# A change to a kernel

A Trainium2 kernel in Tile. Each change is traced through the code before it is run; then its result is given, and at the end why.

## The inputs

From the reference program:

~~~python
D_MODEL = 1024
BATCH = 1
SEQ = 256
DEPTH = 2
N_A_LAYERS = DEPTH // 2
N_B_LAYERS = DEPTH - N_A_LAYERS
HEAD_DIM = 64
SB_HEADS = D_MODEL // HEAD_DIM
NSA_HEADS = D_MODEL // HEAD_DIM
NSA_KV_GROUPS = 4
NSA_HPG = NSA_HEADS // NSA_KV_GROUPS
CMP_LEN = 32
CMP_STRIDE = 16
CMP_HIDDEN = 256
SEL_LEN = 64
SEL_TOPK = 16
WINDOW = 512
D_FF = 4 * D_MODEL
ROPE_THETA = 500000.0
ROT_DIM = HEAD_DIM // 4
Q_BLOCK = 128
NORM_EPS = 1e-5
NEG = -1e30
FORCED_SCORE = 1e6
kernel_name = "yoco_stickbreaking_nsa_hybrid"
_drawn_inputs = setup_inputs
def setup_inputs(seed: int = 0) -> dict:
    key = jax.random.key(seed)
    ks = jax.random.split(key, 16)
    f32 = jnp.float32
    def w(k, shape, fan_in):
        return jax.random.normal(k, shape, f32) * fan_in ** -0.5
    x = jax.random.normal(ks[0], (BATCH, SEQ, D_MODEL), f32)
    norm_gain = 1.0 + 0.02 * jax.random.normal(ks[1], (DEPTH, 2, D_MODEL), f32)
    sb_w_qkv = w(ks[2], (N_A_LAYERS, D_MODEL, 3 * SB_HEADS * HEAD_DIM), D_MODEL)
    sb_w_o = w(ks[3], (N_A_LAYERS, SB_HEADS * HEAD_DIM, D_MODEL), SB_HEADS * HEAD_DIM)
    kv_norm = 1.0 + 0.02 * jax.random.normal(ks[4], (D_MODEL,), f32)
    nsa_w_kv = w(ks[5], (D_MODEL, 3 * 2 * NSA_KV_GROUPS * HEAD_DIM), D_MODEL)
    cmp_pos = 0.1 * jax.random.normal(ks[6], (2, CMP_LEN, HEAD_DIM), f32)
    cmp_w1 = w(ks[7], (2, CMP_LEN * HEAD_DIM, CMP_HIDDEN), CMP_LEN * HEAD_DIM)
    cmp_w2 = w(ks[8], (2, CMP_HIDDEN, HEAD_DIM), CMP_HIDDEN)
    nsa_w_q = w(ks[9], (N_B_LAYERS, D_MODEL, NSA_HEADS * HEAD_DIM + 3 * NSA_HEADS), D_MODEL)
    nsa_gate_b = 0.1 * jax.random.normal(ks[10], (N_B_LAYERS, 3 * NSA_HEADS), f32)
    nsa_w_o = w(ks[11], (N_B_LAYERS, NSA_HEADS * HEAD_DIM, D_MODEL), NSA_HEADS * HEAD_DIM)
    mlp_w1 = w(ks[12], (DEPTH, D_MODEL, D_FF), D_MODEL)
    mlp_w2 = w(ks[13], (DEPTH, D_FF, D_MODEL), D_FF)
    final_norm = 1.0 + 0.02 * jax.random.normal(ks[14], (D_MODEL,), f32)
    return {"x": x, "norm_gain": norm_gain, "sb_w_qkv": sb_w_qkv, "sb_w_o": sb_w_o,
            "kv_norm": kv_norm, "nsa_w_kv": nsa_w_kv, "cmp_pos": cmp_pos, "cmp_w1": cmp_w1,
            "cmp_w2": cmp_w2, "nsa_w_q": nsa_w_q, "nsa_gate_b": nsa_gate_b, "nsa_w_o": nsa_w_o,
            "mlp_w1": mlp_w1, "mlp_w2": mlp_w2, "final_norm": final_norm}
def setup_inputs(seed=0):
    import zlib
    import numpy as np
    out = dict(_drawn_inputs(seed))
    spreads = {}
    factors = {'kv_norm': 8.0, 'cmp_pos': 3.185, 'nsa_gate_b': 6.347, 'final_norm': 2.868}
    for name, (base, spread) in spreads.items():
        noise = np.random.default_rng([zlib.crc32(name.encode()), seed]).standard_normal(out[name].shape)
        drawn = base * np.exp(spread * noise) if base else spread * noise
        out[name] = __import__('jax').numpy.asarray(drawn.astype(out[name].dtype))
    for name, factor in factors.items():
        out[name] = (out[name] * factor).astype(out[name].dtype)
    return out
~~~

## The kernel

This version passes the check below. Parts that the changes do not touch are left out, as marked.

~~~python
from contextlib import ExitStack
import concourse.bass as bass
import concourse.tile as tile
from concourse import mybir
from concourse._compat import with_exitstack
F32 = mybir.dt.float32
F32R = mybir.dt.float32r
BF16 = mybir.dt.bfloat16
AF = mybir.ActivationFunctionType
OP = mybir.AluOpType
AX = mybir.AxisListType
P = 128
D = 1024
T = 2
NK = D // P
NH = 16
DH = 64
NP = NH // 2
NG = 4
NC = 15
DFF = 4096
NFC = 16
NGN = 6
NV = 4
EPS = 1e-5
NEG = -1e30
GELU_C = 2.0 * 0.7978845608028654
FEWER = tuple(range(2, 14))
C_ID, C_CA, C_CAP, C_ANY, C_COS, C_SIN, C_BLK, C_PW, C_END = (
    0, 128, 256, 640, 642, 674, 706, 710, 711)
SEG = P + 1
ROW = 3 * SEG
INS = (
# ... lines 34 to 38 left out
NSA = (
# ... lines 40 to 54 left out
def hybrid_kernel(ctx, tc, x, xca, xcb, eye, gcols, gfin, wqk, wva, wvb, wo0, wkv, wq, wg, rot, wo1, w1, w2, cw1, cw2, cpos, gate_b, cmask, consts, out):
    nc = tc.nc
    cp = ctx.enter_context(tc.tile_pool(name="cp", bufs=1))
    wp = ctx.enter_context(tc.tile_pool(name="wp", bufs=3))
    sp = ctx.enter_context(tc.tile_pool(name="sp", bufs=2))
    ps = ctx.enter_context(tc.tile_pool(name="ps", bufs=4, space=bass.MemoryType.PSUM))
    nc.scalar.preload_act_table_set("natural_log_exp_and_others")
    def f32(a):
        return a.bitcast(F32)
    def big(shape, dt, name):
        return cp.tile(shape, dt, tag="e", name=name, bufs=3)
    def pair(shape, name):
        return cp.tile([P, 2, *shape], F32R, tag="x", name=name, bufs=2)
    def bank(name, dt=F32):
        return ps.tile([P, 512], dt, tag="a", name=name, bufs=4)
    def bank2(name):
        return ps.tile([P, 512], F32, tag="z", name=name, bufs=4)
    stream = []
    def feed(src, n, plain=False):
        stream.append((src, n, plain))
        return len(stream) - 1
    made, raws = [], {}
    ahead = [0]
    cur, at = [-1], [0, 0]
    mixed = {}
    sums = []
    def fetch():
        while ahead[0] < len(stream) and stream[ahead[0]][2]:
            ahead[0] += 1
        if ahead[0] < len(stream):
            j = ahead[0]
            src, n, _ = stream[j]
            raws[j] = big([P, n], F32, "raw") if j == NV - 1 else wp.tile([P, n], F32, tag="raw", name="raw", bufs=4)
            if j in mixed:
                nc.sync.dma_start(raws[j][:, 0:1536], src[:, 512:2048])
            elif j >= NV:
                nc.sync.dma_start(raws[j], src)
            ahead[0] += 1
    def v_load(j, a, b):
        q = 2 * j + a // D
        src = wva[4 * j + a // 512] if q < 3 else wvb[q - 3]
        nc.sync.dma_start(raws[j][:, a:b], src)
    pinned = [False]
    def dve(ins):
        if pinned[0]:
            tc.keep_in_program_order(ins)
    def cast(dh, dl, src, r):
        nc.scalar.copy(dh[:, r], src[:, r])
        dve(nc.vector.tensor_sub(dl[:, r], src[:, r], f32(dh[:, r])))
    owed = []
    def split(pin=False):
        j, c = at
        src, n, plain = stream[j]
        if plain:
            made.append([wp.tile([P, n], F32, tag=f"w{a}", name="wc", bufs=3) for a in "hl"])
            for a in range(2):
                nc.sync.dma_start(made[j][a], src[a])
            at[:] = (j + 1, 0)
            return
        if c == 0:
            made.append((wp.tile([P, n], F32R, tag="wh", name="wh", bufs=3),
                         wp.tile([P, n], F32R, tag="wl", name="wl", bufs=3)))
        if j in mixed:
            h, lo = made[j]
            raw = raws[j]
            tx, th, tl = mixed[j]
            t = tx.rearrange("p a q -> p (a q)")
            if c == 0:
                cast(h, lo, raw, slice(0, 1536))
                at[:] = (j, 1024)
            else:
                dve(nc.vector.tensor_add(tx[:, 2], tx[:, 1], raw[:, 0:512]))
                dve(nc.vector.tensor_add(tx[:, 3], tx[:, 2], raw[:, 1024:1536]))
                fetch()
                for r in (slice(0, D), slice(D, 2 * D)):
                    owed.append((th, tl, t, r))
                at[:] = (j + 1, 0)
            return
        m = n // 4 if j < 2 else n // 2
        r = slice(c, c + m)
        h, lo = made[j]
        ins = nc.scalar.copy(h[:, r], raws[j][:, r])
        if pin:
            tc.keep_in_program_order(ins)
        dve(nc.vector.tensor_sub(lo[:, r], raws[j][:, r], f32(h[:, r])))
        at[:] = (j, c + m) if c + m < n else (j + 1, 0)
        if c + m == n:
            fetch()
    def pay(k=1):
        for _ in range(min(k, len(owed))):
            cast(*owed.pop(0))
            if len(owed) % 2 == 0 and sums:
                for part in sums.pop(0)():
                    part()
    def W(i, n=None, keep=None):
        while at[0] < i or at[0] == i and n is not None and at[1] < n or at[0] == i and n is None:
            split()
        cur[0] = max(cur[0], i if keep is None else keep)
        return made[i]
    def step(k=1, end=None, pin=False):
        for _ in range(k):
            if at[0] < min(cur[0] + 3, end or len(stream)):
                split(pin)
    i_v = [feed(None, 2 * D) for j in range(NV)]
    i_qk = [feed(wqk[p], 2048) for p in range(NP)]
    i_o0 = [[feed(wo0[n, i], 2048) for n in range(2)] for i in range(2)]
    def feed_mlp(layer):
        wa, wb = [], []
        for c in range(NFC):
            wa.append(feed(w1[layer, c], 2048))
            if 0 < c < NFC - 1:
                wb.append(feed(w2[layer, c - 1], 2048))
        return wa, wb + [feed(w2[layer, c], 2048) for c in (NFC - 2, NFC - 1)]
    i_m = [feed_mlp(0)]
    i_kv, i_c, i_q, i_o1 = [{} for _ in range(3)], [{}, {}], {}, [{}, {}]
    for f, *a in NSA:
        if f == "kv":
            i_kv[a[0]][a[1]] = feed(wkv[a[0], a[1]], 2048)
        elif f == "cw" and a[1] == 0:
            i_c[a[0]] = feed(cw1[a[0]], 2048, True)
        elif f == "q" and a[1] == 0:
            i_q[a[0]] = feed(wq[a[0]], 2048)
        elif f == "o" and a[1] not in i_o1[a[0]]:
            i_o1[a[0]][a[1]] = feed(wo1[a[1], a[0]], 2048)
    i_m.append(feed_mlp(1))
    strict = [False]
    def pe(ins):
        if strict[0]:
            tc.keep_in_program_order(ins)
    def mm3(o, a, b, first, last):
        pe(nc.tensor.matmul(o, a[0], b[0], start=first, stop=False, skip_group_check=True))
        pe(nc.tensor.matmul(o, a[0], b[1], start=False, stop=False, skip_group_check=True))
        pe(nc.tensor.matmul(o, a[1], b[0], start=False, stop=last, skip_group_check=True))
    def mm(o, a, b, first, last):
        pe(nc.tensor.matmul(o, a, b, start=first, stop=last, skip_group_check=True))
    def tr(o, a):
        pe(nc.tensor.transpose(o, a, ident))
    def wide(o, a, xt, k, part, first, last):
        if part == 0:
            mm(o, a[0], xt[2][:, k, :, :], first, False)
        else:
            mm(o[:, 0:T * P], a[1], xt[0][:, k, :], False, last)
    def tok(xt, k, t):
        return xt[0][:, k, t * P:(t + 1) * P], xt[1][:, k, t * P:(t + 1) * P]
    def both(xt, k):
        return xt[0][:, k, :], xt[1][:, k, :]
    def cut(hl, a, b):
        return hl[0][:, a:b], hl[1][:, a:b]
    zero = cp.tile([P, 512], BF16, name="zero")
    nc.vector.memset(zero, 0.0)
    ident = cp.tile([P, P], F32, name="ident")
    hres = [cp.tile([P, D], F32, name=f"hres{t}") for t in range(T)]
    gc = cp.tile([P, NGN * NK], F32, name="gc")
    cst = cp.tile([P, C_END], F32, name="cst")
    cbf = cp.tile([P, 2 * P], BF16, name="cbf")
    ident_b, cam_b = cbf[:, 0:P], cbf[:, P:2 * P]
    ident_r = cp.tile([P, P], F32R, name="ident_r")
    cmb = cp.tile([P, 3 * P], BF16, name="cmb")
    npow = cst[:, C_PW:C_PW + 1]
    def var_of(parts_):
        ss = sp.tile([P, 2], F32, name="ss")
        for i, src in enumerate(parts_):
            sq = sp.tile([P, D], F32, name="sq", tag="y")
            tc.keep_in_program_order(
                nc.scalar.activation(sq[:, 0:src.shape[1]], src, AF.Square, accum_out=ss[:, i:i + 1]))
        v = sp.tile([P, 1], F32, name="v", bufs=4)
        if len(parts_) == 2:
            nc.vector.tensor_add(ss[:, 0:1], ss[:, 0:1], ss[:, 1:2])
        nc.vector.tensor_scalar(v, ss[:, 0:1], 1.0 / D, EPS, op0=OP.mult, op1=OP.add)
        return v
    def rstd_of(*parts_):
        r = sp.tile([P, 1], F32, name="r", bufs=4)
        nc.gpsimd.tensor_tensor(r, var_of(parts_), npow, op=OP.pow)
        return r
    def xt_tr(half, bk=bank2):
        pt = [bk(f"pt{b}").rearrange("p (j q) -> p j q", j=2) for b in range(2)]
        for b in range(2):
            for j in range(2):
                k = 4 * half + 2 * j + b
                for t in range(T):
                    nc.tensor.transpose(pt[b][:, j, t * P:(t + 1) * P], hres[t][:, k * P:(k + 1) * P], ident)
        return pt
    def xt_evac(pt, half, gi, xt):
        for j in range(2):
            for b in range(2):
                k = 4 * half + 2 * j + b
                g = gc[:, gi * NK + k:gi * NK + k + 1]
                nc.scalar.activation(xt[0][:, k, :], pt[b][:, j, :], AF.Copy, scale=g)
                nc.vector.scalar_tensor_tensor(xt[1][:, k, :], pt[b][:, j, :], g, f32(xt[0][:, k, :]),
                                               op0=OP.mult, op1=OP.subtract)
    def xt_tiles(tag):
        xp = cp.tile([P, NK, 2, T * P], F32R, tag="x", name=f"x{tag}", bufs=2)
        return xp[:, :, 0, :], xp[:, :, 1, :], xp
    def o_evac(oT, po, p):
        nc.scalar.copy(oT[0][:, p, :], po[:, 0:T * P])
        nc.vector.tensor_sub(oT[1][:, p, :], po[:, 0:T * P], f32(oT[0][:, p, :]))
    def res(n, t, a, r=None, c=slice(0, 512)):
        hv = hres[t][:, n * 512 + c.start:n * 512 + c.stop]
        a = a[:, c]
        if r is None:
            nc.vector.tensor_add(hv, a, hv)
        else:
            nc.vector.scalar_tensor_tensor(hv, a, r, hv, op0=OP.mult, op1=OP.add)
    def out_proj(oT, idx, hooks):
        acc = [[None, None], [None, None]]
        order = [(0, n, kk) for ks in (range(3), range(3, 4)) for n in range(2) for kk in ks]
        order += [(1, 0, 0), (1, 0, 1), (1, 0, 2), (1, 1, 0), (1, 0, 3), (1, 1, 1), (1, 1, 2), (1, 1, 3)]
        for q, (i, n, kk) in enumerate(order):
# ... lines 263 to 266 left out
            if q in (0, 2, 4, 6, 8, 10, 12, 14):
                step(pin=q >= 7)
            k = 4 * i + kk
            for t in range(T):
# ... lines 271 to 276 left out
    def mlp(layer, gi, xt, mid, late, ap):
        wa, wb = i_m[layer]
        tps = [pair([2 * D], "tp"), ap.tile([P, 2, 2 * D], F32R, name="tq", bufs=1)]
        def sum_up(i):
            j = wb[FEWER[i]]
            src = stream[j][0]
            tx = big([P, 4, 512], F32, "tx")
            parts_ = (lambda: nc.gpsimd.dma_start(tx[:, 0:2], src[:, 0:512][:, None, :].to_broadcast([P, 2, 512])),
                      lambda: nc.gpsimd.dma_start(tx[:, 0:2], src[:, 512:1536].rearrange("p (a q) -> p a q", a=2),
                                                  accum_op=OP.add))
            mixed[j] = tx, tps[i % 2][:, 0], tps[i % 2][:, 1]
            return parts_
        for c in FEWER:
            mixed[wb[c]] = None
        sums[:] = [lambda i=i: sum_up(i) for i in range(len(FEWER))]
        bank_of = {}
        last_few = FEWER[-1]
        plain = ((2, 1, 0, 512), (2, 3, 0, 1536), (4, 0, 0, 512), (4, 2, 0, 1536),
                 (5, 0, 0, 0), (5, 2, 0, 1024), (3, 4, 0, 0), (3, 5, 0, 1024))
        fewer = ((1, 1, 0, 0), (2, 3, 0, 1024), (3, 7, 0, 512), (5, 5, 1, 0),
                 (7, 4, 1, 512), (6, 6, 1, 1024), (4, 2, 1, 1536))
        def product(m, a, kind, o, hT, c, q=slice(0, 512), o_bank=None, first=False):
            w = W(wb[c])
            if kind:
                pay(len(owed))
                w = mixed[wb[c]][1:]
            if o_bank is None:
                first = m not in bank_of
                if first:
                    bank_of[m] = bank(f"acc{m}") if 2 <= m <= 5 else zs[{1: 1, 6: 3, 7: 2}[m]]
                o_bank = bank_of[m]
            mm3(o_bank[:, q], (hT[0][:, a, :], hT[1][:, a, :]), cut(w, o + q.start, o + q.stop), first,
                c == NFC - 1 or c == last_few and m in (1, 6, 7))
        def second(c, hT, part):
            ps_ = fewer if c in FEWER else plain
            for e in (ps_[:4], ps_[4:], ps_[4:6], ps_[6:])[part]:
                product(*e, hT, c)
        zs = []
        def begin(c, keep=None):
            w = W(wa[c], keep=keep)
            pu = [bank2(f"pu{f}") for f in range(2)]
            begun[c] = w, pu
            if c < 2:
                products(c, [(f, k, i) for k in range(NK // 2) for f in range(2) for i in range(2)])
        begun = {}
        parts = {}
        def products(c, ks):
            w, pu = begun[c]
            for j, (f, k, i) in enumerate(ks):
                if j % 16 == 0 and (c or j):
                    step()
                wide(pu[f], cut(w, k * 256 + f * P, k * 256 + (f + 1) * P), xt, k, i, k == 0, k == NK - 1)
                if k == NK - 1 and i:
                    evac(c, f, pu[f])
        def evac(c, f, pu):
            if c not in parts:
                parts[c] = ap.tile([P, 2, 512], F32, name="mr", bufs=1), ap.tile([P, 512], F32, name="mu")
            r, u = parts[c]
            with tc.high_priority(offset=300):
                nc.scalar.copy(r[:, f, :], pu)
            if f:
                dve(nc.vector.tensor_add(u.rearrange("p (f q) -> p f q", f=2), r[:, :, 0:256], r[:, :, 256:512]))
        def hidden(c, between=lambda i: None):
            r, u = parts.pop(c)
            few = c in FEWER
            uv = u.rearrange("p (f q) -> p f q", f=2)
            dve(nc.vector.scalar_tensor_tensor(uv, uv, 0.0, rb[:, None, :].to_broadcast([P, 2, T * P]), op0=OP.max, op1=OP.mult))
            hx = ap.tile([P, 8, P], F32, name="hx")
            nc.scalar.activation(hx[:, 0:4, :].rearrange("p a q -> p (a q)"), u, AF.Square)
            between(0)
            hh = ap.tile([P, 8, P], F32R, name="hh", bufs=3)
            hl = ap.tile([P, 8, P], F32R, name="hl", bufs=3)
            if few:
                dve(nc.vector.tensor_sub(hx[:, 4:6], hx[:, 0:1].to_broadcast([P, 2, P]), hx[:, 1:3]))
                dve(nc.vector.tensor_sub(hx[:, 6], hx[:, 5], hx[:, 1]))
                dve(nc.vector.tensor_add(hx[:, 7], hx[:, 3], hx[:, 6]))
                r = slice(1, 8)
            else:
                dve(nc.vector.tensor_sub(hx[:, 4:6], hx[:, 1:4:2], hx[:, 0:4:2]))
                r = slice(0, 6)
            nc.scalar.copy(hh[:, r], hx[:, r])
            between(1)
            dve(nc.vector.tensor_sub(hl[:, r], hx[:, r], f32(hh[:, r])))
            return hh, hl
        def fold():
            c0, c1 = slice(0, 512), slice(512, 1024)
            y = sp.tile([P, D], F32, name="fold", tag="y")
            u2, u3 = y[:, c0], y[:, c1]
            nc.scalar.copy(u2, bank_of[1])
            nc.vector.tensor_add(hres[1][:, c0], bank_of[1], hres[1][:, c0])
            nc.vector.tensor_add(u2, bank_of[6], u2)
            nc.vector.tensor_sub(u3, u2, bank_of[7])
            nc.vector.tensor_sub(hres[1][:, c1], hres[1][:, c1], u2)
            nc.vector.tensor_add(hres[0][:, c0], hres[0][:, c0], u3)
            nc.vector.tensor_sub(hres[0][:, c1], hres[0][:, c1], u3)
        begin(0)
        pt = xt_tr(1, bank)
        begin(1)
        xt_evac(pt, 1, gi, xt)
        strict[0] = True
        rest = [(f, k, i) for f in range(2) for i in range(2) for k in range(NK // 2, NK)]
        held = []
        rb = ap.tile([P, T * P], F32, name="rb", bufs=1)
        rs_ = [rstd_of(hres[t]) for t in range(T)]
        for two in zip(*[sums.pop(0)() for _ in range(3)]):
            for part in two:
                tc.keep_in_program_order(part())
        products(0, rest)
        products(1, rest[:8])
        pr = bank("pr")
        for t in range(T):
            mm(pr[:, t * P:(t + 1) * P], rs_[t].to_broadcast([P, P]), ident, t == 0, True)
        with tc.high_priority(offset=300):
            nc.scalar.copy(rb, pr[:, 0:T * P])
            first_two = [(0, hidden(0))]
        products(1, rest[8:])
        z1 = begun[1][1]
        with tc.high_priority(offset=300):
            first_two.append((1, hidden(1)))
        begin(2, wb[0])
        z0 = begun[2][1]
        zs += [z0[0], z0[1], z1[0], z1[1]]
        products(2, [(f, k, i) for f in range(2) for i in range(2) for k in range(NK)])
        prev = 2, hidden(2)
        for it in first_two:
            for i in range(2):
                step()
                second(*it, i)
        done = None
        for c in range(3, NFC):
            pinned[0] = c < NFC - 1
            pu = [zs[0], zs[2]] if c == 3 else [zs[0], zs[0]]
            keep = wb[done[0]] if done and done[0] not in FEWER else None
            begun[c] = W(wa[c], keep=keep), pu
            products(c, [(0, k, i) for i in range(2) for k in range(NK)])
            if done:
                step()
                second(*done, 1 if c < NFC - 1 else 2)
            W(wa[c])
            pay(2)
            products(c, [(1, k, i) for i in range(2) for k in range(NK)])
            if c < NFC - 1:
                W(wb[c - 1])
                prev_ = prev
                prev = c, hidden(c, lambda i: step())
                second(*prev_, 0)
                done = prev_
                if c == NFC - 2:
                    late()
            else:
                second(*done, 3)
                held.append(prev)
                prev = c, hidden(c)
                fold()
        pinned[0] = False
        held.append(prev)
        strict[0] = False
        def hook(i, t, n, q, a):
            res(n, t, a, None, q if q.start else slice(0, 512))
            if t == 0 and n == 1:
                res(1, 1, a)
            mid(i, t, n, q)
        whole = slice(0, 512)
        by_n = [(t, n, whole) for n in range(2) for t in range(T)]
        by_t = [(t, n, whole) for t in range(T) for n in range(2)][:-1] + [(1, 1, slice(0, 256)), (1, 1, slice(256, 512))]
        which = {(0, 0): plain[2:4], (0, 1): plain[4:6], (1, 0): plain[0:2], (1, 1): plain[6:8]}
        order = by_t if layer else by_n
        for t, n, q in order[:3]:
            step()
            for e in which[t, n]:
                product(*e, held[0][1], held[0][0], q)
        for i, (t, n, q) in enumerate(order):
            es = which[t, n]
            own = bank2("accq") if q.start else None
            for c, hT in held[i < 3:]:
                for e in es:
                    product(*e, hT, c, q, own if own is not None else bank_of[e[0]], own is not None and c == held[0][0] and e is es[0])
            hook(i, t, n, q, own if own is not None else bank_of[es[0][0]])
    def layer0(ap):
        warm = bank2("warm")
        for i in range(9):
            mm(warm, zero[:, 0:P], zero, True, True)
        xt = xt_tiles("a")
        v = big([P, T, D], F32, "v0")
        pv = [[bank(f"pv{t}{n}") for n in range(2)] for t in range(T)]
        def v_proj(k):
            j, kk = divmod(k, 2)
            for n in range(2):
                w = W(i_v[j], kk * D + (n + 1) * 512)
                if n == 0:
                    step(2 if k > 2 else 1, NV if k < 6 else len(stream))
                for t in range(T):
                    mm3(pv[t][n], tok(xt, k, t), cut(w, kk * D + n * 512, kk * D + (n + 1) * 512),
                        k == 0, k == NK - 1)
        xin = big([P, NK, T * P], F32, "xin")
        def x_load(k, m):
            nc.sync.dma_start(xin[:, k:k + m, :].rearrange("p k q -> p (k q)"), xca[k] if m == 1 else xcb)
        def x_cut(k, m):
            for k in range(k, k + m):
                g = gc[:, k:k + 1]
                if k == 0:
                    nc.vector.tensor_scalar(xt[0][:, k, :], xin[:, k, :], g, None, op0=OP.mult)
                else:
                    nc.scalar.activation(xt[0][:, k, :], xin[:, k, :], AF.Copy, scale=g)
                nc.vector.scalar_tensor_tensor(xt[1][:, k, :], xin[:, k, :], g, f32(xt[0][:, k, :]),
                                               op0=OP.mult, op1=OP.subtract)
        for j in range(NV):
            fetch()
        nc.scalar.dma_start(gc, gcols)
        x_load(0, 1)
# ... lines 487 to 502 left out
        craw = ap.tile([P, 3 * P], F32, name="craw", bufs=1)
# ... lines 504 to 515 left out
        go_on = ap.tile([P, 2 * ROW], BF16, name="go_on", bufs=1)
# ... lines 517 to 522 left out
        rbq = ap.tile([P, 2, T * P], F32, name="rbq", bufs=1)
        pr = bank2("pr")
        for t in range(T):
            mm(pr[:, t * P:(t + 1) * P], rstd[t].to_broadcast([P, P]), ident, t == 0, True)
        nc.vector.tensor_scalar(rbq[:, 0, :], pr[:, 0:T * P], 0.125, None, op0=OP.mult)
        nc.vector.tensor_copy(rbq[:, 1, :], pr[:, 0:T * P])
# ... lines 529 to 535 left out
        def proj(p, hooks={}):
            w = W(i_qk[p])
            qkT = ap.tile([P, 2, T * P], F32, name="qkT", bufs=3)
            for half in range(2):
                qk = bank("qk") if p else bank2("qk")
                for j in range(2 * NK):
                    if j == 0:
                        step()
                    for f in hooks.get(2 * NK * half + j, ()):
                        f()
# ... lines 546 to 548 left out
                lo = ap.tile([P, T * P], F32, name="qlo", bufs=2)
                o = qkT[:, half, :]
                with tc.high_priority(offset=300):
                    nc.scalar.copy(lo, qk[:, T * P:2 * T * P])
                    nc.vector.tensor_add(o, qk[:, 0:T * P], lo)
                    (nc.vector if half else nc.gpsimd).tensor_tensor(o, o, rbq[:, half], op=OP.mult)
            live[p] = qkT
        def scores(p):
# ... lines 557 to 559 left out
            for hd in range(2):
                r = slice(hd * DH, (hd + 1) * DH)
                mm(z[hd][:, 0:256], qT[r, P:2 * P], kT[r, :], True, False)
            for hd in range(2):
                r = slice(hd * DH, (hd + 1) * DH)
                mm(z[hd][:, 256:384], qT[r, 0:P], kT[r, 0:P], False, True)
            e = ap.tile([P, 2 * ROW], F32, name="sbe", bufs=3)
            nc.gpsimd.memset(e.rearrange("p (b c) -> p b c", b=6)[:, :, P:SEG], NEG)
# ... lines 568 to 572 left out
            s = ap.tile([P, 2 * ROW], F32, name="sbs", bufs=2)
            nc.scalar.activation(s, e, AF.Exp)
            nc.scalar.activation(s, s, AF.Ln, bias=1.0)
            nc.vector.tensor_tensor_scan(s[:, ::-1], s[:, ::-1], go_on[:, ::-1], 0.0, OP.add, OP.mult)
            nc.vector.tensor_sub(e, e, s)
            nc.scalar.activation(e, e, AF.Exp)
            live[p] = e
        def turn(p):
            e = live[p]
            at = ap.tile([P, 2, 384], F32, name="sbt")
            for hd in range(2):
                pt = bank2("pa")
                for i, b in enumerate((2, 0, 1)):
                    c = hd * ROW + b * SEG
                    nc.tensor.transpose(pt[:, i * P:(i + 1) * P], e[:, c:c + P], ident)
                with tc.high_priority(offset=300):
                    nc.scalar.copy(at[:, hd, :], pt[:, 0:384])
            live[p] = at
        def values(p):
            a = live.pop(p)
            po = bank2("po") if p >= NP - 3 else bank("po")
            for b in range(2):
                for hd in range(2):
                    r = slice(hd * DH, (hd + 1) * DH)
                    cs = slice(p * P + hd * DH, p * P + (hd + 1) * DH)
                    q = (slice(0, 256), slice(256, 384))[b]
                    mm(po[r, b * P:2 * P], v[:, b, cs], a[:, hd, q], b == 0, b == 1)
            with tc.high_priority(offset=300):
                o_evac(oT, po, p)
        do = {"S": scores, "T": turn, "V": values}
        def inside(n):
            h = {}
            for m, k, f, p in INS:
                if m == n:
                    h.setdefault(k, []).append(lambda f=f, p=p: do[f](p))
            return h
        for n in range(NP):
            proj(n, inside(n))
        xn = xt_tiles("n")
        out_proj(oT, i_o0, {**inside(NP), 15: [lambda: xt_evac(xt_tr(0), 0, 1, xn)]})
        return xn
    def nsa(xk, pt0, ap):
        gbs = ap.tile([P, 48], F32, name="gbs")
        nc.scalar.dma_start(gbs, gate_b.to_broadcast([P, 48]))
        pos = ap.tile([P, 2, 16], F32, name="pos")
        nc.scalar.dma_start(pos, cpos)
        cw2s = ap.tile([P, 2, 2, DH], F32, name="cw2s")
        nc.scalar.dma_start(cw2s, cw2)
        cs = ap.tile([P, 2, T * P], F32, name="cs")
        nc.scalar.dma_start(cs, rot)
        graw = ap.tile([P, NK, 48], F32, name="graw", tag="pT", bufs=2)
        nc.scalar.dma_start(graw, wg)
        wgp = ap.tile([P, NK, 2, 48], F32R, name="wgp", tag="pT", bufs=2)
        nc.scalar.copy(wgp[:, :, 0, :], graw)
        nc.vector.tensor_sub(wgp[:, :, 1, :], graw, f32(wgp[:, :, 0, :]))
        raw = big([P, 2, 4, T * P], F32, "kv0")
        bt0 = big([P, 16, DH], F32, "bt")
        kT = big([P, 2, 2, 2, T * P], F32, "kT")
        rb = ap.tile([P, T * P], F32, name="rb")
        vs = [ap.tile([P, 2, 256], F32, name=f"vs{t}") for t in range(T)]
# ... lines 633 to 636 left out
        def swap_halves(a, b):
            nc.sync.dma_start(b[DH:P], a[0:DH])
            nc.sync.dma_start(b[0:DH], a[DH:P])
        def kv_proj(n, i):
# ... lines 641 to 643 left out
            for kk in range(4):
                if n == 0 and i == 0 and kk == 2:
                    pts.append(xt_tr(1))
                    xt_evac(pts[1], 1, 4, xk)
                if kk % 2 == 0:
                    step()
                k = 4 * i + kk
                if n == 2:
# ... lines 652 to 654 left out
                for c in range(4):
                    o = kk * 512 + c * P
                    mm3(pk[n][c // 2][:, c % 2 * 256:c % 2 * 256 + 256], cut(w, o, o + P), both(xk, k),
                        k == 0 and c % 2 == 0, k == NK - 1)
            if n == 0 and i == 0:
                rstd.extend([rstd_of(hres[t]) for t in range(T)])
            if i == 0:
# ... lines 662 to 665 left out
        def scales():
            pr = bank2("pr")
            for t in range(T):
                mm(pr[:, t * P:(t + 1) * P], rstd[t].to_broadcast([P, P]), ident, t == 0, True)
            nc.scalar.copy(rb, pr[:, 0:T * P])
            for c in range(2):
                nc.vector.tensor_tensor(raw[:, 0, 2 * c:2 * c + 2], pk[0][c].rearrange("p (a q) -> p a q", a=2),
                                        rb[:, None, :].to_broadcast([P, 2, T * P]), op=OP.mult)
            swap_halves(raw[:, 0], raw[:, 1])
            nc.gpsimd.tensor_tensor(cs, cs, rb[:, None, :].to_broadcast([P, 2, T * P]), op=OP.mult)
        def rotate(out, src, sign, eng):
            x = ap.tile([P, 2, T * P], F32, name="qx", tag="qx", bufs=2)
            nc.vector.stream_shuffle(x, src, swap)
            eng.tensor_tensor(out, src, cs[:, 0:1, :].to_broadcast([P, 2, T * P]), op=OP.mult)
            sn = cs[:, 1:2, :].to_broadcast([P, 2, T * P])
            if sign > 0:
                nc.vector.tensor_tensor(x, x, sn, op=OP.mult)
                nc.vector.tensor_add(out, out, x)
            else:
                nc.vector.scalar_tensor_tensor(x, x, -1.0, sn, op0=OP.mult, op1=OP.mult)
                nc.vector.tensor_sub(out, x, out)
        def keys_rot(br):
            ku = ap.tile([P, 2, T * P], F32, name="ku", tag="qx", bufs=2)
            nc.scalar.copy(ku, pk[1][br].rearrange("p (a q) -> p a q", a=2))
            rotate(kT[:, 0, br], ku, 1, nc.gpsimd)
            swap_halves(kT[:, 0, br], kT[:, 1, br])
        pools = {"a": bank, "z": bank2}
        M = NG * NC
# ... lines 694 to 696 left out
        def gather(c):
            bt = bt0 if c == 0 else ap.tile([P, 16, DH], F32, name="bt", tag="pT", bufs=2)
            nc.gpsimd.memset(bt[:, :, M:DH], 0.0)
            b = bt[:, :, 0:M].rearrange("p j (g n) -> p j g n", g=NG)
            for hf in range(2):
                for par in range(2):
                    r = slice(hf * DH, (hf + 1) * DH)
                    base = raw[r, int(par != hf), 2 * c, hf:hf + 1]
                    win = bass.AP(tensor=base.tensor, offset=base.offset,
                                  ap=[list(base.ap[0]), [256, 2], [2, 16], [16, NC]])
                    pb = pos[r, c, :][:, None, :, None].to_broadcast([DH, 2, 16, NC])
                    dst = b[r, :, par::2, :].rearrange("p j g n -> p g j n")
                    nc.vector.tensor_tensor(dst, win, pb, op=OP.add)
            blk[c] = bt
        def cw_proj(c, i):
            nonlocal ph
            if c == 0 and i == 0:
                ph = bank("ph")
            w = W(i_c[c])[i]
            for jj in range(8):
                if jj % 4 == 0:
                    step()
                j, r = 8 * i + jj, slice(jj % 2 * DH, (jj % 2 + 1) * DH)
                mm(ph[r, c * 256:(c + 1) * 256], blk[c][:, j, :], w[:, jj * 256:(jj + 1) * 256], c == 0 and j < 2, j > 13)
        gates = ap.tile([P, T, 48], F32, name="gates")
        def gate_proj():
            pg = bank2("pg")
            for k in range(NK):
                mm(pg[0:96, 0:T * P], wgp[:, k].rearrange("p a c -> p (a c)"), xq[0][:, k, :], k == 0, False)
                mm(pg[0:48, 0:T * P], wgp[:, k, 0, :], xq[1][:, k, :], False, k == NK - 1)
            gT = ap.tile([96, T * P], F32, name="gT", tag="pe", bufs=6)
            nc.scalar.copy(gT, pg[0:96, 0:T * P])
            live["gT"] = gT
        def gate_turn():
            pg = bank2("pgt")
            gT = live.pop("gT")
            for t in range(T):
                pe(nc.tensor.transpose(pg[:, t * 96:(t + 1) * 96], gT[:, t * P:(t + 1) * P], ident[0:96, 0:96]))
            g2 = ap.tile([P, T, 96], F32, name="g2", tag="pe", bufs=6)
# ... lines 736 to 740 left out
            nc.scalar.activation(gates, gates, AF.Exp, scale=-1.0)
            nc.vector.tensor_scalar(gates, gates, 1.0, None, op0=OP.add)
            nc.vector.reciprocal(gates, gates)
            nc.vector.tensor_tensor(gates[:, :, 0:NH], gates[:, :, 0:NH],
# ... lines 745 to 747 left out
        def q_proj(g, half, hooks={}):
# ... lines 749 to 752 left out
            for k in range(4 * half, 4 * half + 4):
                if k % 4 == 0:
                    step()
                for f in hooks.get(k, ()):
                    f()
                for j in range(2):
                    mm3(pq[:, j * 256:(j + 1) * 256], cut(w, k * 256 + j * P, k * 256 + (j + 1) * P), both(xq, k),
                        k == 0 and j == 0, k == NK - 1)
            if half:
                pq = live.pop(("q", g)).rearrange("p (j q) -> p j q", j=2)
                nc.scalar.activation(qu[:, g], pq, AF.Copy, scale=0.125)
        def q_rot(g, eng="p"):
            rotate(qr[:, g], qu[:, g], -1, nc.gpsimd if eng == "p" else nc.vector)
        xq = xt_tiles("q")
        def tokens_q(half):
            xt_evac(pts[half], half, 2, xq)
        fold = ap.tile([P, M], F32, name="fold")
        nc.gpsimd.tensor_add(fold, ident[:, 0:M], ident[:, DH:DH + M])
        def gelu():
            hs = sp.tile([P, 512], F32, name="hs", tag="y")
            nc.scalar.copy(hs, ph)
            live["h"] = hs
        def cmp_hid(bk="a"):
            hs = live.pop("h")
            hx = pools[bk]("pht")[:, 0:4 * M]
            for j in range(4):
                mm(hx[:, j * M:(j + 1) * M], hs[:, j * P:(j + 1) * P], fold, j == 0, True)
            hu = ap.tile([P, 4 * M], F32, name="hu")
            nc.scalar.activation(hu, hx, AF.Square, scale=0.044715 ** 0.5)
            nc.vector.scalar_tensor_tensor(hu, hu, 1.0, hx, op0=OP.add, op1=OP.mult)
            nc.vector.tensor_scalar(hu, hu, -25.0, None, op0=OP.max)
            nc.scalar.activation(hu, hu, AF.Exp, scale=-GELU_C)
            nc.scalar.activation(hu, hu, AF.Ln, bias=1.0)
            nc.scalar.activation(hu, hu, AF.Exp, scale=-1.0)
            nc.vector.tensor_mul(hu, hu, hx)
            hv = sp.tile([P, 2 * NG, 4, 16], F32, name="hv", tag="y")
            nc.gpsimd.memset(hv[:, :, :, NC:16], 0.0)
            nc.scalar.copy(hv[:, :, :, 0:NC], hu[:, 2 * M:4 * M].rearrange("p (g n) -> p g n", n=NC)[:, :, None, :]
                           .to_broadcast([P, 2 * NG, 4, NC]))
            live["hid"] = hu[:, 0:2 * M].rearrange("p (e m) -> p e m", e=2), hv
        def cmp_kv():
            hidT, hv = live.pop("hid")
            pc = bank("pkc")
            for e in range(2):
                mm(pc[:, 0:M], w2d[:, e].rearrange("p a d -> p (a d)"), hidT[:, e, :], e == 0, e == 1)
            for hf in range(2):
                r = slice(hf * DH, (hf + 1) * DH)
                nc.vector.tensor_copy(kcb[r, :, 16 * hf:16 * hf + NC], pc[r, 0:M].rearrange("p (g n) -> p g n", g=NG))
            pvc = bank("pvc")
            half = [slice(g % 2 * DH, g % 2 * DH + DH) for g in range(NG)]
            for gp in range(2):
                for e in range(2):
                    for g in (2 * gp, 2 * gp + 1):
                        mm(pvc[half[g], g * DH:(g + 1) * DH], hv[:, e * NG + g].rearrange("p r n -> p (r n)"), cw2s[:, 1, e, :],
                           gp == 0 and e == 0, e == 1)
            for g in range(NG):
                nc.vector.tensor_tensor(vcb[half[g], g], pvc[half[g], g * DH:(g + 1) * DH][:, None, :].to_broadcast([DH, 4, DH]),
                                        cst[half[g], C_BLK:C_BLK + 4][:, :, None].to_broadcast([DH, 4, DH]), op=OP.mult)
        def cmp_scores(hf, bk="z"):
            pc = pools[bk]("pss")
            for i in range(4):
                p = 4 * hf + i
                mm(pc[32 * i:32 * i + 32, 0:T * P], kcb[:, p // 2, :], qu[:, p // 2, p % 2, :], True, False)
            mm(pc[:, 0:T * P], cmb[:, 0:P], cmb[:, P:3 * P], False, True)
            sT = ap.tile([P, T * P], F32, name="sT")
            nc.scalar.copy(sT, pc[:, 0:T * P])
            live["sT", hf] = sT
        def cmp_probs(hf, bk="z"):
# ... lines 821 to 826 left out
            mx = ap.tile([P, n], F32, name="cmx")
            nc.vector.tensor_reduce(mx, pv, axis=AX.X, op=OP.max)
            full = ap.tile([P, n, 16], F32, name="ce", bufs=2)
# ... lines 830 to 834 left out
            sm = ap.tile([P, n], F32, name="csm")
# ... lines 836 to 841 left out
        def cmp_tr(hf, bk="z"):
            pt = pools[bk]("pct")
            e = live.pop(("c", hf))
            for t in range(T):
                tr(pt[:, t * P:(t + 1) * P], e[:, 8 * t:8 * t + 8, :].rearrange("p h n -> p (h n)"))
            nc.scalar.copy(pcT[:, hf, :], pt[:, 0:T * P])
        kcb = ap.tile([P, NG, 32], F32, name="kcb")
        nc.gpsimd.memset(kcb, 0.0)
        w2d = ap.tile([P, 2, 2, DH], F32, name="w2d")
        nc.gpsimd.tensor_copy(w2d, cw2s[:, 0, :, None, :].to_broadcast([P, 2, 2, DH]))
        vcb = ap.tile([P, NG, 4, DH], F32, name="vcb")
        pcT = ap.tile([P, NG // 2, T * P], F32, name="pcT")
        nc.gpsimd.memset(vcb, 0.0)
        nmask = ap.tile([P, 2 * P], F32, name="nmask")
        nc.gpsimd.memset(nmask[:, 0:P], 0.0)
        nc.gpsimd.tensor_scalar(nmask[:, P:2 * P], cst[:, C_CA:C_CA + P], -1.0, None, op0=OP.mult)
        def scores(p, bks="zzzz"):
# ... lines 859 to 865 left out
            nm = ap.tile([P, 2, T, 2], F32, name="nm", bufs=2)
            rs = ap.tile([P, 2, T, 2], F32, name="rs", bufs=3)
            pes = [ap.tile([P, 768], F32, name="pe", bufs=6) for hd in range(2)]
# ... lines 869 to 878 left out
        def weights(p):
            rs, pes = live.pop(("s", p))
            nc.vector.reciprocal(rs, rs)
            gh = gates.rearrange("p t (c h) -> p h t c", c=3)[:, 2 * p:2 * p + 2, :, 1:3]
            nc.vector.tensor_tensor(rs, rs, gh, op=OP.mult)
            for t in (1, 0):
                for hd in range(2):
                    n = P * (t + 1)
                    sv = (pes[hd][:, 512:768], pes[hd][:, 0:512])[t].rearrange("p (b k) -> p b k", b=2)
                    nc.gpsimd.tensor_tensor(sv, sv, rs[:, hd, t, :][:, :, None].to_broadcast([P, 2, n]), op=OP.mult)
            live["e", p] = pes
        def turn(p, bks="aaa"):
            pes = live.pop(("e", p))
            pT = ap.tile([P, 12 * P], F32, name="pT", bufs=2)
# ... lines 893 to 924 left out
        def o_proj(i, n, kk):
            w = W(i_o1[i][n])
            if kk % 2 == 0:
                step()
            k = 4 * i + kk
            for t in range(T):
                if k == 0:
                    acc[n, t] = bank(f"acc{t}{n}")
                mm3(acc[n, t], tok(oT, k, t), cut(w, kk * 512, (kk + 1) * 512), k == 0, k == NK - 1)
        def residual(n, t):
            res(n, t, acc[n, t])
        xn = None
        def tokens_n():
            nonlocal xn
            xn = xt_tiles("n")
            xt_evac(xt_tr(0), 0, 3, xn)
# ... lines 941 to 949 left out
    def scoped(f, name, *a, bufs=2):
        with tc.tile_pool(name=name, bufs=bufs) as ap:
            return f(*a, ap)
    xn = scoped(layer0, "l0")
    nxt = []
    def to_nsa(i, *_):
        if i == 2:
            nxt.append(xt_tiles("k"))
            nxt.append(xt_tr(0))
            xt_evac(nxt[1], 0, 4, nxt[0])
    scoped(mlp, "m0", 0, 1, xn, to_nsa, lambda: None)
    xn = scoped(nsa, "l1", *nxt, bufs=1)
    ssq = [sp.tile([P, 3], F32, name=f"ssq{t}", bufs=1) for t in range(T)]
    ys = []
    def final_tiles():
        ys.append(big([P, D], F32, "gf"))
        nc.sync.dma_start(ys[0], gfin.to_broadcast([P, D]))
        for t in range(T):
            ys.append(big([P, 2, D], F32, f"ys{t}"))
    def finish(i, t, n, q):
# ... lines 970 to 982 left out
        r = sp.tile([P, 1], F32, name="r", bufs=4)
# ... lines 984 to 1012 left out
def _cmask():
    import numpy as np
    c = np.zeros((P, 3 * P), np.float32)
    n = np.arange(NC)
    c[0:NC, 0:P] = np.arange(P)[None, :] % 16 == n[:, None]
    c[0:NC, P:3 * P] = np.where(n[:, None] * 16 + 31 <= np.arange(T * P)[None, :], 0.0, NEG)
    return c
# ... lines 1020 to 1022 left out
    def cont(v):
        return np.ascontiguousarray(v)
    def blocks(w, nk, cw):
        k, n = w.shape
        return cont(w.reshape(k // (nk * P), nk, P, n // cw, cw).transpose(3, 0, 2, 1, 4)
                    .reshape(n // cw, k // (nk * P), P, nk * cw))
# ... lines 1029 to 1067 left out
def kernel(**inputs):
# ... lines 1069 to 1074 left out
    for name, a in _layout(inputs).items():
        arrays[f"in_{name}"] = a
        args.append(nc.dram_tensor(f"in_{name}", a.shape, _mybir.dt.from_np(a.dtype), kind="ExternalInput").ap())
    args.append(nc.dram_tensor("out_0", (T * P, D), F32, kind="ExternalOutput").ap())
# ... lines 1079 to 1083 left out
~~~

## The check

Each version is built for the chip and then run in the instruction-level simulator with its race detector on. The run must end, and the outputs must be finite and agree with the reference within bounds. A version can fail by a data race, a semaphore race, a deadlock, NaN or inf, wrong values, a read of memory that it has not written, or a refusal by the build. The simulator fills memory that was never written with NaN and refuses most reads of bytes that still belong to an earlier tile. Tile gives a tile its slot at its first write; tiles of one tag take their slots in the order in which the code first writes them, while other ready work may be reordered; a deadlock over slots is found when the kernel is built. The race detector takes semaphore waits and drains, with what follows from them, as order. Queue order serves between TensorE's matmuls and transposes, except in the row-tile case below; on another engine it does not order a compute instruction's write after an earlier compute instruction's read, whatever the distance. It also counts as data races, when nothing orders them, two engines on one PSUM bank and 32-partition quadrant, reads included; two matmuls from different row tiles of one tiling mode into one bank and quadrant; and two Pool instructions in which different Q7 cores both read or both write the same 16 partitions, the cores being counted from each operand's start partition. A wait on an engine's compute instruction covers its earlier compute instructions. Most reads of SBUF or PSUM bytes last written under another tensor's name are refused, padding included.

## Change 1, to the kernel above

~~~diff
--- before.py
+++ after.py
@@ -98,11 +98,14 @@
     def dve(ins):
         if pinned[0]:
             tc.keep_in_program_order(ins)
+    act = dve
     def cast(dh, dl, src, r):
-        nc.scalar.copy(dh[:, r], src[:, r])
-        dve(nc.vector.tensor_sub(dl[:, r], src[:, r], f32(dh[:, r])))
+        act(nc.scalar.copy(dh[:, r], src[:, r]))
+        return lambda: dve(nc.vector.tensor_sub(dl[:, r], src[:, r], f32(dh[:, r])))
     owed = []
     def split(pin=False):
+        begin_split(pin)()
+    def begin_split(pin=False):
         j, c = at
         src, n, plain = stream[j]
         if plain:
@@ -110,7 +113,7 @@
             for a in range(2):
                 nc.sync.dma_start(made[j][a], src[a])
             at[:] = (j + 1, 0)
-            return
+            return lambda: None
         if c == 0:
             made.append((wp.tile([P, n], F32R, tag="wh", name="wh", bufs=3),
                          wp.tile([P, n], F32R, tag="wl", name="wl", bufs=3)))
@@ -120,32 +123,39 @@
             tx, th, tl = mixed[j]
             t = tx.rearrange("p a q -> p (a q)")
             if c == 0:
-                cast(h, lo, raw, slice(0, 1536))
                 at[:] = (j, 1024)
-            else:
-                dve(nc.vector.tensor_add(tx[:, 2], tx[:, 1], raw[:, 0:512]))
-                dve(nc.vector.tensor_add(tx[:, 3], tx[:, 2], raw[:, 1024:1536]))
-                fetch()
-                for r in (slice(0, D), slice(D, 2 * D)):
-                    owed.append((th, tl, t, r))
-                at[:] = (j + 1, 0)
-            return
+                return cast(h, lo, raw, slice(0, 1536))
+            dve(nc.vector.tensor_add(tx[:, 2], tx[:, 1], raw[:, 0:512]))
+            dve(nc.vector.tensor_add(tx[:, 3], tx[:, 2], raw[:, 1024:1536]))
+            fetch()
+            for r in (slice(0, D), slice(D, 2 * D)):
+                owed.append((j, th, tl, t, r))
+            at[:] = (j + 1, 0)
+            return lambda: None
         m = n // 4 if j < 2 else n // 2
         r = slice(c, c + m)
         h, lo = made[j]
         ins = nc.scalar.copy(h[:, r], raws[j][:, r])
-        if pin:
+        if pin or pinned[0]:
             tc.keep_in_program_order(ins)
-        dve(nc.vector.tensor_sub(lo[:, r], raws[j][:, r], f32(h[:, r])))
         at[:] = (j, c + m) if c + m < n else (j + 1, 0)
-        if c + m == n:
-            fetch()
+        def rest():
+            dve(nc.vector.tensor_sub(lo[:, r], raws[j][:, r], f32(h[:, r])))
+            if c + m == n:
+                fetch()
+        return rest
+    def begin_pay():
+        low = cast(*owed.pop(0)[1:])
+        last = len(owed) % 2 == 0
+        def rest():
+            low()
+            if last and sums:
+                for part in sums.pop(0)():
+                    part()
+        return rest
     def pay(k=1):
         for _ in range(min(k, len(owed))):
-            cast(*owed.pop(0))
-            if len(owed) % 2 == 0 and sums:
-                for part in sums.pop(0)():
-                    part()
+            begin_pay()()
     def W(i, n=None, keep=None):
         while at[0] < i or at[0] == i and n is not None and at[1] < n or at[0] == i and n is None:
             split()
@@ -298,7 +308,7 @@
         def product(m, a, kind, o, hT, c, q=slice(0, 512), o_bank=None, first=False):
             w = W(wb[c])
             if kind:
-                pay(len(owed))
+                pay(sum(e[0] <= wb[c] for e in owed))
                 w = mixed[wb[c]][1:]
             if o_bank is None:
                 first = m not in bank_of
@@ -320,10 +330,10 @@
                 products(c, [(f, k, i) for k in range(NK // 2) for f in range(2) for i in range(2)])
         begun = {}
         parts = {}
-        def products(c, ks):
+        def products(c, ks, steps=True):
             w, pu = begun[c]
             for j, (f, k, i) in enumerate(ks):
-                if j % 16 == 0 and (c or j):
+                if steps and j % 16 == 0 and (c or j):
                     step()
                 wide(pu[f], cut(w, k * 256 + f * P, k * 256 + (f + 1) * P), xt, k, i, k == 0, k == NK - 1)
                 if k == NK - 1 and i:
@@ -333,17 +343,18 @@
                 parts[c] = ap.tile([P, 2, 512], F32, name="mr", bufs=1), ap.tile([P, 512], F32, name="mu")
             r, u = parts[c]
             with tc.high_priority(offset=300):
-                nc.scalar.copy(r[:, f, :], pu)
+                act(nc.scalar.copy(r[:, f, :], pu))
             if f:
                 dve(nc.vector.tensor_add(u.rearrange("p (f q) -> p f q", f=2), r[:, :, 0:256], r[:, :, 256:512]))
         def hidden(c, between=lambda i: None):
             r, u = parts.pop(c)
             few = c in FEWER
             uv = u.rearrange("p (f q) -> p f q", f=2)
+            between(0)
             dve(nc.vector.scalar_tensor_tensor(uv, uv, 0.0, rb[:, None, :].to_broadcast([P, 2, T * P]), op0=OP.max, op1=OP.mult))
             hx = ap.tile([P, 8, P], F32, name="hx")
-            nc.scalar.activation(hx[:, 0:4, :].rearrange("p a q -> p (a q)"), u, AF.Square)
-            between(0)
+            act(nc.scalar.activation(hx[:, 0:4, :].rearrange("p a q -> p (a q)"), u, AF.Square))
+            between(1)
             hh = ap.tile([P, 8, P], F32R, name="hh", bufs=3)
             hl = ap.tile([P, 8, P], F32R, name="hl", bufs=3)
             if few:
@@ -354,10 +365,33 @@
             else:
                 dve(nc.vector.tensor_sub(hx[:, 4:6], hx[:, 1:4:2], hx[:, 0:4:2]))
                 r = slice(0, 6)
-            nc.scalar.copy(hh[:, r], hx[:, r])
-            between(1)
+            act(nc.scalar.copy(hh[:, r], hx[:, r]))
+            between(2)
             dve(nc.vector.tensor_sub(hl[:, r], hx[:, r], f32(hh[:, r])))
+            between(3)
             return hh, hl
+        def between(c, low):
+            lows = [low]
+            def at_(i):
+                if i == 0:
+                    if c in FEWER:
+                        lows.append(begin_split())
+                    else:
+                        step()
+                elif i == 1:
+                    for f in lows:
+                        if f:
+                            f()
+                    lows[:] = [begin_split()] if c + 2 < NFC else []
+                elif i == 2:
+                    if c in FEWER:
+                        begin_split()
+                else:
+                    for f in lows:
+                        f()
+                    if c in FEWER:
+                        pay()
+            return at_
         def fold():
             c0, c1 = slice(0, 512), slice(512, 1024)
             y = sp.tile([P, D], F32, name="fold", tag="y")
@@ -408,19 +442,23 @@
             pu = [zs[0], zs[2]] if c == 3 else [zs[0], zs[0]]
             keep = wb[done[0]] if done and done[0] not in FEWER else None
             begun[c] = W(wa[c], keep=keep), pu
-            products(c, [(0, k, i) for i in range(2) for k in range(NK)])
+            products(c, [(0, k, i) for i in range(2) for k in range(NK)], False)
+            if c < NFC - 1:
+                W(wa[c + 1])
+                if c == 3:
+                    pay()
+                low = begin_pay() if owed else None
+            else:
+                step()
             if done:
-                step()
                 second(*done, 1 if c < NFC - 1 else 2)
             W(wa[c])
-            pay(2)
-            products(c, [(1, k, i) for i in range(2) for k in range(NK)])
+            products(c, [(1, k, i) for i in range(2) for k in range(NK)], False)
             if c < NFC - 1:
                 W(wb[c - 1])
-                prev_ = prev
-                prev = c, hidden(c, lambda i: step())
-                second(*prev_, 0)
-                done = prev_
+                second(*prev, 0)
+                done = prev
+                prev = c, hidden(c, between(c, low))
                 if c == NFC - 2:
                     late()
             else:
~~~

### Trace

1. The diff in order.
   - `act = dve`; `cast` keeps its ScalarE copy in order and returns the VectorE subtraction as a closure.
   - `split` becomes `begin_split(pin)()`. `begin_split` returns the second half of the work: nothing for plain parts and mixed sums, the `lo` subtraction (plus `fetch()` on the last part) for ordinary ones. Tags `wh`, `wl`, three slots each, and `raw`, four.
   - `owed` entries carry `j`; `begin_pay` returns `rest` (low half, then the next `sums`).
   - `product` pays only entries up to `wb[c]`.
   - `products` gets `steps`; `evac` and `hidden` pin their ScalarE work; `hidden` calls `between` at 0 to 3.
   - New `between(c, low)` spreads splits over `hidden`.
   - The main loop calls `W(wa[c + 1])`, begins a payment, and runs `second(*prev, 0)` before `hidden`.

2. Stream indices. `feed_mlp` appends `wa[c]`, then `wb[c - 1]` for 0 < c < 15. With base B: wa0 = B, wa1 = B+1, wb0 = B+2, wa2 = B+3, wb1 = B+4, wa3 = B+5, wb2 = B+6, wa4 = B+7, wb3 = B+8, wa5 = B+9. In general wa_c = B+2c-1 and wb_c = B+2c+2 up to c = 13; then wa15 = B+29, wb14 = B+30, wb15 = B+31. `FEWER` is 2 to 13, so B+6, B+8, ... are mixed.

3. Position `at` on entering c = 3. The `first_two` products use `W(wb0)` and `W(wb1)`, so `cur` is B+4 and `step` stops at `at[0] < B+7`. `W(wa[3])` gives `cur` B+5. `W(wa[4])` runs while `at[0] <= B+7`, since `n` is None, so both halves of wa4 are finished. No step can have gone beyond: the loop's `products` have steps off. So `at == (B+8, 0)`, the start of wb3.

4. Can the W call deadlock over slots? wa4 (B+7) takes the slot of B+4 = wb1, read in `first_two` earlier. At c = 4, wa5 takes the slot of wb2, whose kind-0 reads are in `second(*prev, 0)` of c = 3. Part 1 of `fewer` holds only kind 1, which reads `mixed`. At c = 14, wa15 takes the slot of wb12, read at c = 13. No later reader in program order is left behind; this closes on `ps_ = fewer if c in FEWER` and the split `ps_[:4]` / `ps_[4:]`.

5. Is a deferred low half read too early? At c = 3 `owed` holds the two wb2 entries. `pay()` completes columns 0:1024; `begin_pay()` casts the high half of 1024:2048 and leaves `low`. `second((2, ...), 0)` has one kind-1 entry, `(5, 5, 1, 0)`, which reads columns 0:512. Those are complete. The 512/1024/1536 entries are read one trip later, as `done`, after `low` ran at `between(1)`. At c = 4 the one remaining entry is the second half of wb3, as `pay()` at `between(3)` of c = 3 took the first. No early read here.

6. Do `th`/`tl` of `tps[i % 2]` get overwritten early? The payment for wb_c is written at `between(3)` of `hidden(c)`, over wb_{c-2}. The last readers of that are `second(*done, 1)` earlier in the same trip. Tile orders the write after them.

7. Now `between` at c = 3, `low` not None.
   - i = 0: 3 is in `FEWER`, so `lows.append(begin_split())`. `at` is (B+8, 0): mixed, first part; `h` is cast, `at` becomes (B+8, 1024), the closure is the subtraction.
   - i = 1: both closures run. Then `lows[:] = [begin_split()]`, since 5 < 16. `at` is (B+8, 1024): the two `tensor_add`, `fetch()`, two entries to `owed`, `at` becomes (B+9, 0), and the closure is `lambda: None`.
   - i = 2: `if c in FEWER: begin_split()`. The returned value is thrown away. That is harmless only if this call meets a mixed second part or a plain part. Here `at` is (B+9, 0), wa5.

8. What does that call do for wa5? `stream[B+9]` is not plain and B+9 is not in `mixed`. `c == 0`, so `made.append` makes `wh` and `wl`. `m = n // 2 = 1024`, `r = slice(0, 1024)`. `nc.scalar.copy(h[:, r], ...)` is issued and `at` becomes (B+9, 1024). The subtraction into `lo[:, r]` is only inside `rest`, which is dropped. i = 3 runs only the empty closure left from i = 1 and then `pay()`, which takes from `owed`. Is it done elsewhere? At c = 4, `W(wa[5])` resumes from (B+9, 1024), so it writes `lo[:, 1024:2048]` alone. Nothing writes `lo[:, 0:1024]` of wa5.

9. Is that half read? At c = 5, `begun[5] = W(wa[5])` and `products(5, ...)` call `wide(pu[f], cut(w, k*256 + f*P, ...), xt, k, i, ...)`. With i = 1, `wide` issues `mm(o[:, 0:T * P], a[1], ...)`, where `a[1]` is `lo` at columns k*256 on. For k = 0 to 3 those are columns 0 to 1023, the unwritten ones. The first is k = 0, f = 0, columns 0:128. The `wl` slot belonged to wb2, whose `lo` wrote columns 0:1536, so these bytes are the earlier tile's data and are refused.

10. Does it hold on other trips? After `hidden(3)`, `W(wa[5])` leaves (B+10, 0) = wb4, so c = 4 repeats the pattern and drops wa6's first low half. It continues through c = 13, dropping wa15's. The missing write does not depend on the schedule.

11. Remaining places. The dropped closure for the first half has no `fetch()` (`c + m == n` is false), so the raw ring advances properly and no starvation follows. At c = 14, `step()` sees `at[0]` = B+30 < B+32 and splits half of wb14 completely into B+27's slot, wa14, already read. At c = 15, `owed` is empty, the last low half having run in `hidden(14)`. `mixed[wb5]` is filled at c = 3 when `low`'s `rest` pops `sums`, two trips before its use. The banks of `pu` and `bank_of` are unchanged, with Tile ordering their users. Whether ScalarE pinning together with `high_priority` upsets the builder is not shown by any printed line; program order itself contains no wait on a later instruction in the places traced.

12. Weighing. The only certain fault is the discarded `begin_split()` at i = 2: the first 1024 columns of `wl` for wa5 to wa15 are never written under that tile, and the matmuls of trip 5 in layer 0's MLP read them first. No slot cycle or race was found ahead of it. The forecast is a refused read of another tile's data.

Verdict before the run: it reads memory that it has not written, or goes out of bounds (chance of passing: 3 in 100).

### Result

The version read memory that it had not written, or went out of bounds.

~~~text
RuntimeError: Attempt to read data for sbuf tensor wl_1528 (id: 194) accessed memory that's potentially conflicting with
  - wl_1458 (line 119, id: 181)
~~~

## Trying a fix

Steps 7 to 9 found this. `wl_1528` fits wa5's `lo`, whose columns 0:1024 are never written; `wl_1458`, created at line 119, fits wb2's tile in the reused slot. The repair tried keeps the closure of the i = 2 `begin_split()` and runs it at i = 3.

~~~diff
--- before.py
+++ after.py
@@ -386,5 +386,5 @@
                 elif i == 2:
                     if c in FEWER:
-                        begin_split()
+                        lows.append(begin_split())
                 else:
                     for f in lows:
~~~

The closure now runs at i = 3, so each `wl` of wa5 to wa15 gets columns 0:1024 before `W` adds the rest. It captures its own tile and slice, and adds no tile and no `fetch()`. Trips 3 to 13 repeat the same pattern; trip 14 splits through `step()`. The remaining risk is a build deadlock, or an ordering fault from pinned ScalarE work that the first refusal could have hidden, but the traced order waits on nothing later. Chance of passing: 87 in 100.

The patched version passed the check.

The pass confirms that keeping the closure of the position 2 `begin_split()` and running it at position 3 cures the fault; the patched version was not run on a chip. No order is added beyond what the missing subtraction needs, and no part of the change is given up. The pass also answers the forecast's worry about a deadlock or an ordering fault from the pinned ScalarE work. The printed code shows no other place to mend.

## Why change 1 failed

The deciding rule is the checker's: most reads of bytes last written under another tile's name are refused, and so was this matmul's. The missing write itself comes from the code and from no timing. Before the change, `split` issued the copy into `h` and the subtraction into `lo` in one call, so no caller could drop the second. By the code a chip would also be harmed: the correction matmuls would use stale low halves of other weights.

The trace in hindsight. Step 8 decided it, with steps 9 and 10 carrying it to the read: trip c drops the first low half of wa_{c+2}, for c from 3 to 13.

Step 4 is false in its timing for the `wh` tiles: "At c = 4, wa5 takes the slot of wb2" and "At c = 14, wa15 takes the slot of wb12". The `begin_split()` at position 2 first writes their `wh` tiles in `hidden(3)` and `hidden(13)`, as steps 8 and 10 themselves say. Its conclusion survives, because `second(*prev, 0)` is issued before `hidden` in each trip.

Step 6 is true only of the first half when it says "The payment for wb_c is written at `between(3)` of `hidden(c)`". The second half is cast in trip c + 1, from `begin_pay()` on, as step 5 says of wb3. Its conclusion survives too, because the reads of wb_{c-2} all come in trip c or earlier.

The first result settled step 11's doubt about the builder: that version built and ran as far as the read. The patched version, with the same pinning and `high_priority`, passed the whole check. No second fault was hidden behind the first.

To carry over. When a helper is changed to return its second half as a closure, run every call site by hand and check that each returned closure that still carries work is kept and called, working out which stream part the position counter has reached at that call.
